# Padding rows of the last token tile in the routing phase of a hybrid attention and mixture-of-experts layer

A Trainium2 kernel in raw Bass, reviewed for correctness before it was run.

## The reference

~~~python
import jax, jax.numpy as jnp
from jax import lax
import numpy as np
D_MODEL = 1024
BATCH = 1
SEQ = 1024
DEPTH = 1
DEC_BATCH = 8
DEC_SEQ = 4
PAST_LEN = 2048
PAGE_SIZE = 128
N_HEADS = 8
N_KV_HEADS = 2
HEAD_DIM = 64
Q_GROUP = N_HEADS // N_KV_HEADS
WINDOW = 128
ATTN_WIDTH = N_HEADS * HEAD_DIM
KV_WIDTH = N_KV_HEADS * HEAD_DIM
SGU_GROUPS = 4
SGU_WIDTH = D_MODEL // 2
SGU_GROUP_DIM = SGU_WIDTH // SGU_GROUPS
CHUNK = 128
N_GROUPS = 4
EXPERTS_PER_GROUP = 4
N_EXPERTS = N_GROUPS * EXPERTS_PER_GROUP
TOP_K = 2
D_EXPERT = 256
D_IN = ATTN_WIDTH + 2 * KV_WIDTH + 2 * SGU_WIDTH + 2 * D_MODEL
EPS = 1e-6
NEG_INF = -1e30
kernel_name = "hybrid_swa_sink_sgu_hmoe_step"
def rms_norm(x, g):
    xf = x.astype(jnp.float32)
    y = xf * lax.rsqrt(jnp.mean(xf * xf, axis=-1, keepdims=True) + EPS)
    return (y * g.astype(jnp.float32)).astype(x.dtype)
def layer_norm(x, g, b):
    xf = x.astype(jnp.float32)
    mu = jnp.mean(xf, axis=-1, keepdims=True)
    xc = xf - mu
    y = xc * lax.rsqrt(jnp.mean(xc * xc, axis=-1, keepdims=True) + EPS)
    return (y * g.astype(jnp.float32) + b.astype(jnp.float32)).astype(x.dtype)
def input_branches(x, norm1_g, w_in, q_norm_g, k_norm_g, ln_v_g, ln_v_b):
    b, s = x.shape[0], x.shape[1]
    h = rms_norm(x, norm1_g)
    z = jnp.einsum("bsd,de->bse", h, w_in)
    widths = [ATTN_WIDTH, KV_WIDTH, KV_WIDTH, SGU_WIDTH, SGU_WIDTH, D_MODEL]
    cuts = [int(c) for c in np.cumsum(widths)]
    q, k, v, u, vs, ga, gb = jnp.split(z, cuts, axis=-1)
    q = rms_norm(q.reshape(b, s, N_KV_HEADS, Q_GROUP, HEAD_DIM), q_norm_g)
    k = rms_norm(k.reshape(b, s, N_KV_HEADS, HEAD_DIM), k_norm_g)
    v = v.reshape(b, s, N_KV_HEADS, HEAD_DIM)
    u = jax.nn.gelu(u)
    vs = layer_norm(jax.nn.gelu(vs), ln_v_g, ln_v_b).reshape(b, s, SGU_GROUPS, SGU_GROUP_DIM)
    return q, k, v, u, vs, ga, gb
def window_mask(n_q, n_s):
    t = jnp.arange(n_q)[:, None]
    s = jnp.arange(n_s)[None, :]
    return (s > t) & (s <= t + WINDOW)
def sink_probs(scores, mask, sinks):
    sc = jnp.where(mask, scores, NEG_INF)
    sink = sinks.astype(jnp.float32).reshape(N_KV_HEADS, Q_GROUP, 1, 1)
    m = jnp.maximum(jnp.max(sc, axis=-1, keepdims=True), sink)
    p = jnp.exp(sc - m)
    denom = jnp.sum(p, axis=-1, keepdims=True) + jnp.exp(sink - m)
    return p / denom
def attn_prompt(q, k, v, sinks):
    b, s = q.shape[0], q.shape[1]
    nb = s // WINDOW
    qb = q.reshape(b, nb, WINDOW, N_KV_HEADS, Q_GROUP, HEAD_DIM)
    kb = k.reshape(b, nb, WINDOW, N_KV_HEADS, HEAD_DIM)
    vb = v.reshape(b, nb, WINDOW, N_KV_HEADS, HEAD_DIM)
    pad = ((0, 0), (1, 0), (0, 0), (0, 0), (0, 0))
    kk = jnp.concatenate([jnp.pad(kb, pad)[:, :-1], kb], axis=2)
    vv = jnp.concatenate([jnp.pad(vb, pad)[:, :-1], vb], axis=2)
    scores = jnp.einsum("bnqkgd,bnskd->bnkgqs", qb, kk,
                        preferred_element_type=jnp.float32) * (HEAD_DIM ** -0.5)
    blk_ok = (jnp.arange(nb)[:, None] > 0) | (jnp.arange(2 * WINDOW)[None, :] >= WINDOW)
    mask = window_mask(WINDOW, 2 * WINDOW)[None, None, :, :] & blk_ok.reshape(nb, 1, 1, 2 * WINDOW)[None]
    mask = mask.reshape(1, nb, 1, 1, WINDOW, 2 * WINDOW)
    p = sink_probs(scores, mask, sinks).astype(vv.dtype)
    o = jnp.einsum("bnkgqs,bnskd->bnqkgd", p, vv).reshape(b, s, ATTN_WIDTH)
    return o, k[:, s - WINDOW:], v[:, s - WINDOW:]
def attn_sample(q, k, v, k_buf, v_buf, sinks):
    b, t = q.shape[0], q.shape[1]
    kk = jnp.concatenate([k_buf, k], axis=1)
    vv = jnp.concatenate([v_buf, v], axis=1)
    scores = jnp.einsum("btkgd,bskd->bkgts", q, kk,
                        preferred_element_type=jnp.float32) * (HEAD_DIM ** -0.5)
    mask = window_mask(t, WINDOW + t)
    p = sink_probs(scores, mask, sinks).astype(vv.dtype)
    o = jnp.einsum("bkgts,bskd->btkgd", p, vv).reshape(b, t, ATTN_WIDTH)
    return o, kk[:, t:], vv[:, t:]
def causal_spatial(w_spatial):
    return w_spatial * jnp.tril(jnp.ones((CHUNK, CHUNK), w_spatial.dtype))[None]
def sgu_prompt(u, vs, w_spatial, b_spatial):
    b, s = u.shape[0], u.shape[1]
    nc = s // CHUNK
    vc = vs.reshape(b, nc, CHUNK, SGU_GROUPS, SGU_GROUP_DIM)
    mixed = jnp.einsum("hij,bnjhc->bnihc", causal_spatial(w_spatial), vc) + b_spatial.T[:, :, None]
    return u * mixed.reshape(b, s, SGU_WIDTH)
def sgu_sample(u, vs, w_spatial, b_spatial):
    b, t = u.shape[0], u.shape[1]
    w = causal_spatial(w_spatial)[:, :t, :t]
    mixed = jnp.einsum("hij,bjhc->bihc", w, vs) + b_spatial[:, :t].T[:, :, None]
    return u * mixed.reshape(b, t, SGU_WIDTH), vs
def merge_branches(oa, ob, ga, gb, w_branch_a, w_branch_b, w_out):
    ya = jnp.einsum("bse,ed->bsd", oa, w_branch_a)
    yb = jnp.einsum("bse,ed->bsd", ob, w_branch_b)
    h = jax.nn.sigmoid(ga) * ya + jax.nn.sigmoid(gb) * yb
    return jnp.einsum("bsd,de->bse", h, w_out)
def hier_moe(h, w_rg, b_rg, w_re, b_re, w_gate, w_up, w_down):
    n = h.shape[0]
    gl = (h @ w_rg + b_rg).astype(jnp.float32)
    gidx = jnp.argmax(gl, axis=-1)
    gw = jnp.take_along_axis(jax.nn.softmax(gl, axis=-1), gidx[:, None], axis=1)
    el = (h @ w_re + b_re).astype(jnp.float32).reshape(n, N_GROUPS, EXPERTS_PER_GROUP)
    el_sel = jnp.take_along_axis(el, gidx[:, None, None], axis=1)[:, 0]
    top_l, top_i = lax.top_k(el_sel, TOP_K)
    top_w = jax.nn.softmax(top_l, axis=-1) * gw
    eidx = gidx[:, None] * EXPERTS_PER_GROUP + top_i
    combine = jnp.sum(jax.nn.one_hot(eidx, N_EXPERTS, dtype=jnp.float32) * top_w[..., None], axis=1)
    a = jnp.einsum("nd,edf->nef", h, w_gate)
    bu = jnp.einsum("nd,edf->nef", h, w_up)
    hid = jax.nn.silu(a) * bu * combine[..., None].astype(h.dtype)
    return jnp.einsum("nef,efd->nd", hid, w_down)
def moe_ffn(x, norm2_g, w_rg, b_rg, w_re, b_re, w_gate, w_up, w_down):
    h = rms_norm(x, norm2_g).reshape(-1, D_MODEL)
    return hier_moe(h, w_rg, b_rg, w_re, b_re, w_gate, w_up, w_down).reshape(x.shape)
def setup_inputs(seed: int = 0) -> dict:
    key = jax.random.key(seed)
    ks = jax.random.split(key, 26)
    def nrm(k, shape, scale):
        return jax.random.normal(k, shape, jnp.float32) * scale
    cache_shape = (DEPTH, DEC_BATCH, WINDOW, N_KV_HEADS, HEAD_DIM)
    return {
        "x_prompt": nrm(ks[0], (BATCH, SEQ, D_MODEL), 1.0),
        "x_sample": nrm(ks[1], (DEC_BATCH, DEC_SEQ, D_MODEL), 1.0),
        "cache_k_win": nrm(ks[2], cache_shape, 1.0),
        "cache_v_win": nrm(ks[3], cache_shape, 1.0),
        "norm1_g": 1.0 + nrm(ks[4], (DEPTH, D_MODEL), 0.02),
        "w_in": nrm(ks[5], (DEPTH, D_MODEL, D_IN), D_MODEL ** -0.5),
        "q_norm_g": 1.0 + nrm(ks[6], (DEPTH, HEAD_DIM), 0.02),
        "k_norm_g": 1.0 + nrm(ks[7], (DEPTH, HEAD_DIM), 0.02),
        "attn_sinks": nrm(ks[8], (DEPTH, N_HEADS), 0.5),
        "ln_v_g": 1.0 + nrm(ks[9], (DEPTH, SGU_WIDTH), 0.02),
        "ln_v_b": nrm(ks[10], (DEPTH, SGU_WIDTH), 0.02),
        "w_spatial": nrm(ks[11], (DEPTH, SGU_GROUPS, CHUNK, CHUNK), 0.5 * CHUNK ** -0.5),
        "b_spatial": 1.0 + nrm(ks[12], (DEPTH, SGU_GROUPS, CHUNK), 0.1),
        "w_branch_a": nrm(ks[13], (DEPTH, ATTN_WIDTH, D_MODEL), ATTN_WIDTH ** -0.5),
        "w_branch_b": nrm(ks[14], (DEPTH, SGU_WIDTH, D_MODEL), SGU_WIDTH ** -0.5),
        "w_out": nrm(ks[15], (DEPTH, D_MODEL, D_MODEL), D_MODEL ** -0.5),
        "norm2_g": 1.0 + nrm(ks[16], (DEPTH, D_MODEL), 0.02),
        "w_router_group": nrm(ks[17], (DEPTH, D_MODEL, N_GROUPS), D_MODEL ** -0.5),
        "b_router_group": nrm(ks[18], (DEPTH, N_GROUPS), 0.01),
        "w_router_expert": nrm(ks[19], (DEPTH, D_MODEL, N_EXPERTS), D_MODEL ** -0.5),
        "b_router_expert": nrm(ks[20], (DEPTH, N_EXPERTS), 0.01),
        "w_exp_gate": nrm(ks[21], (DEPTH, N_EXPERTS, D_MODEL, D_EXPERT), D_MODEL ** -0.5),
        "w_exp_up": nrm(ks[22], (DEPTH, N_EXPERTS, D_MODEL, D_EXPERT), D_MODEL ** -0.5),
        "w_exp_down": nrm(ks[23], (DEPTH, N_EXPERTS, D_EXPERT, D_MODEL), D_EXPERT ** -0.5),
    }
def reference(x_prompt, x_sample, cache_k_win, cache_v_win, norm1_g, w_in, q_norm_g, k_norm_g,
              attn_sinks, ln_v_g, ln_v_b, w_spatial, b_spatial, w_branch_a, w_branch_b, w_out,
              norm2_g, w_router_group, b_router_group, w_router_expert, b_router_expert,
              w_exp_gate, w_exp_up, w_exp_down):
    yp, ys = x_prompt, x_sample
    kp_list, vp_list, ks_list, vs_list, sgu_list = [], [], [], [], []
    for l in range(DEPTH):
        q, k, v, u, vsg, ga, gb = input_branches(yp, norm1_g[l], w_in[l], q_norm_g[l], k_norm_g[l],
                                                 ln_v_g[l], ln_v_b[l])
        oa, k_new, v_new = attn_prompt(q, k, v, attn_sinks[l])
        ob = sgu_prompt(u, vsg, w_spatial[l], b_spatial[l])
        yp = yp + merge_branches(oa, ob, ga, gb, w_branch_a[l], w_branch_b[l], w_out[l])
        yp = yp + moe_ffn(yp, norm2_g[l], w_router_group[l], b_router_group[l], w_router_expert[l],
                          b_router_expert[l], w_exp_gate[l], w_exp_up[l], w_exp_down[l])
        kp_list.append(k_new)
        vp_list.append(v_new)
        q, k, v, u, vsg, ga, gb = input_branches(ys, norm1_g[l], w_in[l], q_norm_g[l], k_norm_g[l],
                                                 ln_v_g[l], ln_v_b[l])
        oa, k_buf, v_buf = attn_sample(q, k, v, cache_k_win[l], cache_v_win[l], attn_sinks[l])
        ob, v_open = sgu_sample(u, vsg, w_spatial[l], b_spatial[l])
        ys = ys + merge_branches(oa, ob, ga, gb, w_branch_a[l], w_branch_b[l], w_out[l])
        ys = ys + moe_ffn(ys, norm2_g[l], w_router_group[l], b_router_group[l], w_router_expert[l],
                          b_router_expert[l], w_exp_gate[l], w_exp_up[l], w_exp_down[l])
        ks_list.append(k_buf)
        vs_list.append(v_buf)
        sgu_list.append(v_open)
    new_k_prompt = jnp.stack(kp_list)
    new_v_prompt = jnp.stack(vp_list)
    new_k_sample = jnp.stack(ks_list)
    new_v_sample = jnp.stack(vs_list)
    new_vsgu_sample = jnp.stack(sgu_list)
    return (yp, ys, new_k_prompt, new_v_prompt, new_k_sample, new_v_sample, new_vsgu_sample)
_drawn_inputs = setup_inputs
def setup_inputs(seed=0):
    import zlib
    import numpy as np
    out = dict(_drawn_inputs(seed))
    spreads = {}
    factors = {'q_norm_g': 7.52,
     'k_norm_g': 2.701,
     'attn_sinks': 64.0,
     'ln_v_g': 24.016,
     'ln_v_b': 22.647,
     'b_router_group': 3.91,
     'b_router_expert': 12.592,
     'norm2_g': 3.42}
    for name, (base, spread) in spreads.items():
        noise = np.random.default_rng([zlib.crc32(name.encode()), seed]).standard_normal(out[name].shape)
        drawn = base * np.exp(spread * noise) if base else spread * noise
        out[name] = __import__('jax').numpy.asarray(drawn.astype(out[name].dtype))
    for name, factor in factors.items():
        out[name] = (out[name] * factor).astype(out[name].dtype)
    return out
~~~

## The kernel before

This version gave wrong values:

~~~text
output 0 (1, 1024, 1024): relative error 6.766e-01 (under 2e-2 is asked for); farthest at (0, 16, 559): -556.0844116210938 for -5.9193596839904785
output 1 (8, 4, 1024): relative error 2.225e-06 (under 2e-2 is asked for); farthest at (4, 3, 673): 13.29409122467041 for 13.294187545776367
output 2 (1, 1, 128, 2, 64): relative error 4.388e-07 (under 2e-2 is asked for); farthest at (0, 0, 31, 1, 28): -1.9503192901611328 for -1.9503289461135864
output 3 (1, 1, 128, 2, 64): relative error 4.949e-07 (under 2e-2 is asked for); farthest at (0, 0, 12, 0, 49): -1.405838966369629 for -1.405835747718811
output 4 (1, 8, 128, 2, 64): relative error 1.950e-07 (under 2e-2 is asked for); farthest at (0, 3, 126, 0, 5): 8.880413055419922 for 8.880407333374023
output 5 (1, 8, 128, 2, 64): relative error 8.421e-08 (under 2e-2 is asked for); farthest at (0, 0, 126, 0, 49): 3.3036346435546875 for 3.30363130569458
output 6 (1, 8, 4, 4, 128): relative error 5.951e-07 (under 2e-2 is asked for); farthest at (0, 5, 2, 2, 13): 22.45360565185547 for 22.453458786010742
~~~

Parts that the change does not touch are left out, as marked.

~~~python
from contextlib import ExitStack
import concourse.bass as bass
from concourse import mybir
F32 = mybir.dt.float32
F32R = mybir.dt.float32r
I32 = mybir.dt.int32
ALU = mybir.AluOpType
ACT = mybir.ActivationFunctionType
AX_X = mybir.AxisListType.X
P = 128
D = 1024
KD = D // P
SEQ = 1024
DEC_B, DEC_T = 8, 4
NS = DEC_B * DEC_T
NTOK = SEQ + NS
PT = SEQ // P
NT = PT + 1
HEADS, KV, G, HD = 8, 2, 4, 64
AW = HEADS * HD
KVW = KV * HD
QKV = AW + 2 * KVW
WIN = 128
SG = 4
SW = 512
KE = AW // P
OFF_VS = QKV + SW
OFF_GA = QKV + 2 * SW
OFF_GB = OFF_GA + D
TC = NTOK // 3
NG, EPG = 4, 4
NE = NG * EPG
NR = NG + NE
DE = 256
EPS = 1e-6
NEG = -1e30
SLOT = 128
NSTEP = (2 * NTOK + NE * (SLOT - 1)) // SLOT
NSTEP += NSTEP % 2
FAR = 1 << 20
DMA = 16
def rows(t):
    return P if t < PT else NS
def toks(t):
    return slice(t * P, t * P + rows(t))
# ... lines 46 to 74 left out
def attention_phase(nc, io, keep, psum):
    ident, hT, oaT = keep["ident"], (keep["hT_hi"], keep["hT_lo"]), (keep["oaT_hi"], keep["oaT_lo"])
    NP = QKV // P
    w_src = io["w_in"][0].rearrange("(k p) c -> p k c", p=P)
    used = []
    with ExitStack() as ctx:
        def sb(name, shape, dt=F32):
            return ctx.enter_context(nc.sbuf_tensor(name, shape, dt))
        def sem(name):
            used.append(ctx.enter_context(nc.semaphore(name)))
# ... lines 85 to 118 left out
        k_out = sb("k_out", [P, KV, HD])
        s_mask = sb("s_mask", [P, DEC_B * WIN + NS])
        s_sinks = sb("s_sinks", [P, KV])
        s_scores = sp_sb[:, :, :, :].rearrange("p a g s -> p (a g s)")[:, 0:DEC_B * WIN + NS]
        v_cache = w_raw[:, 0]
        k_cache = x_in[:, 0, :].rearrange("p (b c) -> p b c", b=DEC_B)
# ... lines 125 to 153 left out
        N_CONST = 7 + G * KV
# ... lines 155 to 339 left out
        def _(pe):
# ... lines 341 to 442 left out
            for kv in range(KV):
# ... lines 444 to 447 left out
                for c in range(2):
                    pe.matmul(bank(psum, 2 + c), q_all, kT_cache[head, c * 512:(c + 1) * 512], start=True, stop=True)
                pe.matmul(bank(psum, 1)[:, 0:NS], q_all, kT[head, PT, 0:NS], start=True, stop=True).then_inc(ss_made, 1)
                pe.wait_ge(sp_made, kv + 1)
                if kv == 1:
                    pe.wait_ge(spT_copied, 1)
                for b in range(DEC_B):
                    pe.transpose(bank(psum, 6 + b // 4)[:, (b % 4) * P:(b % 4 + 1) * P],
                                 s_scores[:, b * WIN:(b + 1) * WIN], ident[:, :])
                pe.transpose(bank(psum, 0)[0:NS, 0:P], s_scores[:, DEC_B * WIN:], ident[:, :]).then_inc(spT_made, 1)
                pe.wait_ge(spT_copied, kv + 1)
                if kv == 1:
                    pe.wait_ge(so_copied, 1)
                for b in range(DEC_B):
                    pe.matmul(bank(psum, 5)[:, 0:HD], pT_s[:, b, :], v_cache[:, b, kv * HD:(kv + 1) * HD],
                              start=b == 0, stop=False)
                pe.matmul(bank(psum, 5)[:, 0:HD], pT_n[0:NS, :], v_ring[0:NS, PT % 3, kv * HD:(kv + 1) * HD],
                          start=False, stop=True).then_inc(so_made, 1)
            pe.wait_ge(so_copied, 2)
            flat = o_sb[:, :, :, :].rearrange("p k g d -> p (k g d)")
            for c in range(KE):
                mm = pe.transpose(bank(psum, 4)[:, c * P:c * P + NS], flat[0:NS, c * P:(c + 1) * P], ident[0:NS, 0:NS])
            mm.then_inc(oT_made, 1)
        @block.vector
        def _(dve):
# ... lines 473 to 592 left out
            for kv in range(KV):
# ... lines 594 to 596 left out
                for c in range(2):
                    part = slice(c * 512, (c + 1) * 512)
                    dve.tensor_tensor(s_scores[:, part], bank(psum, 2 + c), s_mask[:, part], ALU.add)
                step.did(dve.tensor_tensor(s_scores[:, DEC_B * WIN:], bank(psum, 1)[:, 0:NS], s_mask[:, DEC_B * WIN:],
                                           ALU.add))
                step.did(dve.tensor_reduce(top[:, 0:1], s_scores, AX_X, ALU.max))
# ... lines 603 to 614 left out
                for half in range(2):
                    dve.tensor_copy(pT_s[:, 4 * half:4 * half + 4, :].rearrange("p b c -> p (b c)"), bank(psum, 6 + half))
                dve.tensor_copy(pT_n[0:NS, :], bank(psum, 0)[0:NS, 0:P]).then_inc(spT_copied, 1)
                dve.wait_ge(so_made, kv + 1)
                for g in range(G):
                    q = slice(32 * g, 32 * g + 32)
                    ins = dve.tensor_scalar(o_sb[0:NS, kv, g, :], bank(psum, 5)[q, 0:HD], rden[q, 0:1], None, ALU.mult)
                ins.then_inc(so_copied, 1)
            oa_low(PT)
# ... lines 624 to 629 left out
def sgu_values_phase(nc, io, keep, psum):
    ident, hT, mixT = keep["ident"], (keep["hT_hi"], keep["hT_lo"]), keep["mixT"]
    NP = SW // P
    w_src = io["w_in"][0].rearrange("(k p) c -> p k c", p=P)
    with ExitStack() as ctx:
        def sb(name, shape, dt=F32):
            return ctx.enter_context(nc.sbuf_tensor(name, shape, dt))
        def sem(name):
            return keep["semaphores"].enter_context(nc.semaphore("v_" + name))
# ... lines 639 to 650 left out
        w_mixT = sb("w_mixT", [P, SG, P])
        w_mixT_s = sb("w_mixT_s", [NS, SG, NS])
        b_mix = sb("b_mix", [P, SG, P])
        b_mix_s = sb("b_mix_s", [P, SG, NS])
        const_in, zeroed, blocks_in = sem("const_in"), sem("zeroed"), sem("blocks_in")
        w_in = [sem("w_in_even"), sem("w_in_odd")]
# ... lines 657 to 662 left out
        N_CONST = 4 + DEC_B
        block = ctx.enter_context(nc.Block())
        @block.sync
        def _(sp):
# ... lines 667 to 678 left out
            sp.wait_ge(vs_made, NT)
            sp.dma_start(io["new_vs"].rearrange("a b t g c -> (a b t) (g c)"), vs[0:NS, PT % 2, :]).then_inc(vs_stored, DMA)
            sp.wait_ge(vs_stored, DMA)
        @block.gpsimd
        def _(pool):
# ... lines 684 to 689 left out
            pool.affine_select(out=w_mixT_s[:, :, :], in_=w_mixT_s[:, :, :], compare_op=ALU.is_ge, fill=0.0, base=0,
                               pattern=[[0, SG], [1, NS]], channel_multiplier=-1).then_inc(mix_ready, 1)
            pool.wait_ge(zeroed, 2)
            pool.wait_ge(const_in, DMA * N_CONST)
# ... lines 694 to 777 left out
def sgu_gate_phase(nc, io, keep, psum):
    hT, mixT, obT = (keep["hT_hi"], keep["hT_lo"]), keep["mixT"], (keep["obT_hi"], keep["obT_lo"])
    w_src = io["w_in"][0].rearrange("(k p) c -> p k c", p=P)
    with ExitStack() as ctx:
        def sb(name, shape, dt=F32):
            return ctx.enter_context(nc.sbuf_tensor(name, shape, dt))
        def sem(name):
            return keep["semaphores"].enter_context(nc.semaphore("u_" + name))
# ... lines 786 to 860 left out
def gates_phase(nc, io, keep, psum):
    hT = (keep["hT_hi"], keep["hT_lo"])
    branch = ((keep["oaT_hi"], keep["oaT_lo"]), (keep["obT_hi"], keep["obT_lo"]))
    KB = KD + KE
    w_gate = io["w_in"][0].rearrange("(k p) c -> p k c", p=P)
    w_branch = [io[n][0].rearrange("(k p) c -> p k c", p=P) for n in ("w_branch_a", "w_branch_b")]
    with ExitStack() as ctx:
        def sb(name, shape, dt=F32):
            return ctx.enter_context(nc.sbuf_tensor(name, shape, dt))
        def sem(name):
            return keep["semaphores"].enter_context(nc.semaphore("g_" + name))
# ... lines 872 to 975 left out
def merge_phase(nc, io, keep, psum):
# ... lines 977 to 979 left out
    with ExitStack() as ctx:
        def sb(name, shape, dt=F32):
            return ctx.enter_context(nc.sbuf_tensor(name, shape, dt))
        def sem(name):
            return keep["semaphores"].enter_context(nc.semaphore("m_" + name))
# ... lines 985 to 1002 left out
        BANKS = ((0, 0, 4), (1, 4, 8), (2, 8, NT))
# ... lines 1004 to 1018 left out
        def _(pool):
            def load(d, j):
# ... lines 1021 to 1024 left out
                pool.dma_start(x_in[:, j, 0:PT], x_p[:, :, bass.ds(d * P, P)]).then_inc(x_in_done[j], DMA)
                pool.dma_start(x_in[0:NS, j, PT], io["x"][SEQ:NTOK, bass.ds(d * P, P)]).then_inc(x_in_done[j], DMA)
            over_chunks(pool, load)
        @block.scalar
# ... lines 1029 to 1100 left out
        def _(dve):
# ... lines 1102 to 1117 left out
            def step(d, j):
# ... lines 1119 to 1124 left out
                    part = slice(t0 * P, min(t1 * P, NTOK))
                    ins = dve.tensor_tensor(yT[:, j, part], bank(psum, 2 + b)[:, 0:part.stop - part.start], wT[:, j, part], ALU.add)
                ins.then_inc(yT_made.sem, 1)
                back_made.wait(dve, d)
                dve.tensor_copy(y[0:NS, PT:NT, bass.ds(d * P, P)], bank(psum, 7)[0:NS, 0:P].unsqueeze(1))
                y_rest.wait(dve, d - 1)
                sums = bank(psum, 7)[:, P:P + NT * NR].rearrange("p (t r) -> p t r", r=NR)
                dve.tensor_tensor(lg[:, 0:PT, :], lg[:, 0:PT, :], sums[:, 0:PT], ALU.add)
                dve.tensor_tensor(lg[0:NS, PT, :], lg[0:NS, PT, :], sums[0:NS, PT], ALU.add).then_inc(y_rest.sem, 1)
            over_chunks(dve, step)
def routing_phase(nc, io, keep, psum):
    ident, y, lg = keep["ident"], keep["y"], keep["lg"]
    slot_w, gather_at, scatter_at, step_expert = keep["slot_w"], keep["gather_at"], keep["scatter_at"], keep["step_expert"]
    with ExitStack() as ctx:
        def sb(name, shape, dt=F32):
            return ctx.enter_context(nc.sbuf_tensor("r_" + name, shape, dt))
        def sem(name):
            return keep["semaphores"].enter_context(nc.semaphore("r_" + name))
        hn = sb("hn", [P, 3, D])
        g2 = sb("g2", [P, D])
        bias = sb("bias", [P, NR])
        zeros = sb("zeros", [P, D])
        yss = sb("yss", [P, NT])
        r2 = sb("r2", [P, NT])
        minus_half = sb("minus_half", [P, NT])
        logits = sb("logits", [P, NT, NR])
        g_top = sb("g_top", [P, NT])
        g_exp = sb("g_exp", [P, NT, NG])
        g_sum = sb("g_sum", [P, NT])
        g_pick = sb("g_pick", [P, NT, NG])
        eq = sb("eq", [P, NT, EPG])
        pr_top = sb("pr_top", [P, NT])
        prio = sb("prio", [P, EPG])
        sel4 = sb("sel4", [P, NT, NG, EPG])
        e_sel = sb("e_sel", [P, NT, EPG])
        e_top = sb("e_top", [P, 2, NT])
        e_pick = sb("e_pick", [P, 2, NT, EPG])
        wts = sb("wts", [P, 2, NT])
        ratio = sb("ratio", [P, NT])
        chosen = sb("chosen", [P, 2, NT, NE])
        both = sb("both", [P, NT + 1, NE])
        before = sb("before", [P, NT + 1, NE])
        lower = sb("lower", [P, P])
        ones = sb("ones", [P, P])
        place = sb("place", [P, NT, NE])
        limits = sb("limits", [P, NT])
        over = sb("over", [P, NE, NT])
        steps_of = sb("steps_of", [P, NE])
        step_end = sb("step_end", [P, NE])
        picked = sb("picked", [P, NT, NE])
        slot = sb("slot", [P, 2, NT])
        slot_i = sb("slot_i", [P, 2, NT], I32)
        slot_hi_i = sb("slot_hi_i", [P, 2, NT], I32)
        slot_lo_i = sb("slot_lo_i", [P, 2, NT], I32)
        slot_hi = sb("slot_hi", [P, 2, NT])
        slot_lo = sb("slot_lo", [P, 2, NT])
        slots = sb("slots", [P, P])
        steps = sb("steps", [P, NSTEP])
        number = sb("number", [P, NT])
        in_slot = sb("in_slot", [P, 4, P])
        in_step = sb("in_step", [P, 4, 2, NSTEP])
        found = sb("found", [P, 2, NSTEP])
        empty = sb("empty", [P, NSTEP])
        spare = sb("spare", [P, 1])
        where = sb("where", [P, NSTEP])
        ended = sb("ended", [P, NSTEP, NE])
        expert_f = sb("expert_f", [P, NSTEP])
        slots_i = sb("slots_i", [P, P], I32)
        const_in, consts, stored = sem("const_in"), sem("consts"), sem("stored")
        hn_stored = [sem(f"hn_stored_{b}") for b in range(3)]
        dve_step, squared, meaned, rooted, hn_made = (sem("dve_step"), sem("squared"), sem("meaned"), sem("rooted"),
                                                      sem("hn_made"))
        g_shifted, g_exped, e_shifted, e_exped = sem("g_shifted"), sem("g_exped"), sem("e_shifted"), sem("e_exped")
        sums_ready, sums_made, pair_made, pair_used, found_made = (sem("sums_ready"), sem("sums_made"), sem("pair_made"),
                                                                   sem("pair_used"), sem("found_made"))
        sq_done = sem("sq_done")
        block = ctx.enter_context(nc.Block())
        @block.sync
        def _(sp):
            for t in range(NT):
                sp.dma_start(io["y"][toks(t), :], y[0:rows(t), t, :]).then_inc(stored, DMA)
            sp.wait_ge(consts, 1)
            sp.dma_start(io["y"][NTOK:NTOK + SLOT, :], zeros[:, :]).then_inc(stored, DMA)
            for t in range(NT):
                sp.wait_ge(hn_made, t + 1)
                sp.dma_start(io["hn"][toks(t), :], hn[0:rows(t), t % 3, :]).then_inc(hn_stored[t % 3], DMA)
            sp.wait_ge(stored, DMA * (NT + 1))
            for b in range(3):
                sp.wait_ge(hn_stored[b], DMA * 3)
        @block.gpsimd
        def _(pool):
            pool.memset(zeros[:, :], 0.0).then_inc(consts, 1)
            pool.memset(minus_half[:, :], -0.5).then_inc(consts, 1)
            pool.memset(ones[:, :], 1.0).then_inc(consts, 1)
            pool.memset(lower[:, :], 1.0).then_inc(consts, 1)
            pool.wait_ge(consts, 4)
            pool.affine_select(out=lower[:, :], in_=lower[:, :], compare_op=ALU.is_ge, fill=0.0, base=-1,
                               pattern=[[1, P]], channel_multiplier=-1).then_inc(consts, 1)
            kw = dict(allow_small_or_imprecise_dtypes=True)
            pool.iota(prio[:, :], [[-1, EPG]], base=EPG, channel_multiplier=0, **kw).then_inc(consts, 1)
            pool.iota(limits[:, :], [[SLOT, NT]], base=0, channel_multiplier=0, **kw).then_inc(consts, 1)
            pool.iota(slots[:, :], [[1, P]], base=0, channel_multiplier=0, **kw).then_inc(consts, 1)
            pool.iota(steps[:, :], [[1, NSTEP]], base=0, channel_multiplier=0, **kw).then_inc(consts, 1)
            pool.iota(number[:, :], [[P, NT]], base=1, channel_multiplier=1, **kw).then_inc(consts, 1)
            pool.iota(spare[:, :], [[1, 1]], base=NTOK + 1, channel_multiplier=1, **kw).then_inc(consts, 1)
            pool.wait_ge(meaned, 1)
            pool.tensor_tensor(r2[:, :], yss[:, :], minus_half[:, :], ALU.pow).then_inc(rooted, 1)
        @block.scalar
        def _(act):
            act.dma_start(g2[:, :], io["norm2_g"][0].partition_broadcast(P)).then_inc(const_in, DMA)
            act.dma_start(bias[:, 0:NG], io["b_router_group"][0].partition_broadcast(P)).then_inc(const_in, DMA)
            act.dma_start(bias[:, NG:], io["b_router_expert"][0].partition_broadcast(P)).then_inc(const_in, DMA)
            for t in range(NT):
                if t >= 3:
                    act.wait_ge(squared, t - 2)
                act.activation(hn[:, t % 3, :], y[:, t, :], ACT.Square, accum_out=yss[:, t:t + 1]).then_inc(squared, 1)
            act.wait_ge(g_shifted, 1)
            act.activation(g_exp[:, :, :], g_exp[:, :, :], ACT.Exp).then_inc(g_exped, 1)
            act.wait_ge(e_shifted, 1)
            act.activation(ratio[:, :], ratio[:, :], ACT.Exp).then_inc(e_exped, 1)
        @block.tensor
        def _(pe):
            pe.wait_ge(sums_ready, 1)
            width = (NT + 1) * NE
            flat = [a[:, :, :].rearrange("p t e -> p (t e)") for a in (both, before)]
            pe.matmul(bank(psum, 0)[:, 0:width], lower[:, :], flat[0], start=True, stop=False)
            pe.matmul(bank(psum, 0)[:, 0:width], ones[:, :], flat[1], start=False, stop=True).then_inc(sums_made, 1)
            for n in range(2 * NT):
                pe.wait_ge(pair_made, n + 1)
                pe.matmul(bank(psum, 1)[:, 0:2 * NSTEP], in_slot[:, n % 4, :],
                          in_step[:, n % 4, :, :].rearrange("p a s -> p (a s)"), start=n == 0,
                          stop=n == 2 * NT - 1).then_inc(pair_used, 1)
        @block.vector
        def _(dve):
            step = Step(dve, dve_step)
            did = step.did
            def tt(out, a, b, op):
                did(dve.tensor_tensor(out, a, b, op))
            def over_last(a, n):
                return a.unsqueeze(2).broadcast_to([P, NT, n])
            def first_top(out, values, top):
                tt(out, values, over_last(top, EPG), ALU.is_equal)
                tt(eq[:, :, :], out, prio[:, :].unsqueeze(1).broadcast_to([P, NT, EPG]), ALU.mult)
                did(dve.tensor_reduce(pr_top[:, :], eq[:, :, :], AX_X, ALU.max))
                tt(out, eq[:, :, :], over_last(pr_top[:, :], EPG), ALU.is_equal)
            dve.wait_ge(squared, NT)
            dve.tensor_scalar(yss[:, :], yss[:, :], 1.0 / D, EPS, ALU.mult, ALU.add).then_inc(meaned, 1)
            dve.wait_ge(const_in, DMA * 3)
            dve.wait_ge(consts, 11)
            dve.wait_ge(rooted, 1)
            tt(logits[:, :, :], lg[:, :, :], over_last(r2[:, :], NR), ALU.mult)
            tt(logits[:, :, :], logits[:, :, :], bias[:, :].unsqueeze(1).broadcast_to([P, NT, NR]), ALU.add)
            gl = logits[:, :, 0:NG]
            el = logits[:, :, NG:].rearrange("p t (g e) -> p t g e", g=NG)
            did(dve.tensor_reduce(g_top[:, :], gl, AX_X, ALU.max))
            dve.tensor_tensor(g_exp[:, :, :], gl, over_last(g_top[:, :], NG), ALU.subtract).then_inc(g_shifted, 1)
            first_top(g_pick[:, :, :], gl, g_top[:, :])
            tt(sel4[:, :, :, :], el, g_pick[:, :, :].unsqueeze(3).broadcast_to([P, NT, NG, EPG]), ALU.mult)
            did(dve.tensor_reduce(e_sel[:, :, :], sel4[:, :, :, :].rearrange("p t g e -> p t e g"), AX_X, ALU.add))
            for n in range(2):
                did(dve.tensor_reduce(e_top[:, n, :], e_sel[:, :, :], AX_X, ALU.max))
                first_top(e_pick[:, n, :, :], e_sel[:, :, :], e_top[:, n, :])
                if n == 0:
                    did(dve.scalar_tensor_tensor(e_sel[:, :, :], e_pick[:, 0, :, :], NEG, e_sel[:, :, :], ALU.mult, ALU.add))
            dve.tensor_tensor(ratio[:, :], e_top[:, 1, :], e_top[:, 0, :], ALU.subtract).then_inc(e_shifted, 1)
            for n in range(2):
                tt(chosen[:, n, :, :].rearrange("p t (g e) -> p t g e", g=NG),
                   g_pick[:, :, :].unsqueeze(3).broadcast_to([P, NT, NG, EPG]),
                   e_pick[:, n, :, :].unsqueeze(2).broadcast_to([P, NT, NG, EPG]), ALU.mult)
            for q in range(NS, P, 32):
                did(dve.memset(chosen[q:q + 32, :, PT, :], 0.0))
                did(dve.memset(number[q:q + 32, PT:NT], 0.0))
            did(dve.memset(both[:, NT, :], 0.0))
            tt(both[:, 0:NT, :], chosen[:, 0, :, :], chosen[:, 1, :, :], ALU.add)
            did(dve.memset(before[:, 0, :], 0.0))
            for t in range(NT - 1):
                tt(before[:, t + 1, :], before[:, t, :], both[:, t, :], ALU.add)
            dve.tensor_tensor(before[:, NT, :], before[:, NT - 1, :], both[:, NT - 1, :], ALU.add).then_inc(sums_ready, 1)
            dve.wait_ge(g_exped, 1)
            did(dve.tensor_reduce(g_sum[:, :], g_exp[:, :, :], AX_X, ALU.add))
            dve.wait_ge(e_exped, 1)
            did(dve.tensor_scalar(wts[:, 0, :], ratio[:, :], 1.0, None, ALU.add))
            tt(wts[:, 0, :], wts[:, 0, :], g_sum[:, :], ALU.mult)
            did(dve.reciprocal(wts[:, 0, :], wts[:, 0, :]))
            tt(wts[:, 1, :], wts[:, 0, :], ratio[:, :], ALU.mult)
            dve.wait_ge(sums_made, 1)
            sums = bank(psum, 0)[:, 0:(NT + 1) * NE].rearrange("p (t e) -> p t e", e=NE)
            did(dve.tensor_copy(place[:, :, :], sums[:, 0:NT, :]))
            did(dve.tensor_copy(step_end[:, :], sums[:, NT, :]))
            tt(over[:, :, :], step_end[:, :].unsqueeze(2).broadcast_to([P, NE, NT]),
               limits[:, :].unsqueeze(1).broadcast_to([P, NE, NT]), ALU.is_gt)
            did(dve.tensor_reduce(steps_of[:, :], over[:, :, :], AX_X, ALU.add))
            did(dve.tensor_tensor_scan(step_end[:, :], ones[:, 0:NE], steps_of[:, :], 0.0, ALU.mult, ALU.add))
            tt(steps_of[:, :], step_end[:, :], steps_of[:, :], ALU.subtract)
            did(dve.tensor_scalar(steps_of[:, :], steps_of[:, :], float(SLOT), None, ALU.mult))
            tt(place[:, :, :], place[:, :, :], steps_of[:, :].unsqueeze(1).broadcast_to([P, NT, NE]), ALU.add)
            for n in range(2):
                tt(picked[:, :, :], place[:, :, :], chosen[:, n, :, :], ALU.mult)
                did(dve.tensor_reduce(slot[:, n, :], picked[:, :, :], AX_X, ALU.add))
            did(dve.tensor_copy(slot_i[:, :, :], slot[:, :, :]))
            did(dve.tensor_scalar(slot_hi_i[:, :, :], slot_i[:, :, :], SLOT.bit_length() - 1, None, ALU.logical_shift_right))
            did(dve.tensor_scalar(slot_lo_i[:, :, :], slot_i[:, :, :], SLOT - 1, None, ALU.bitwise_and))
            did(dve.tensor_copy(slot_hi[:, :, :], slot_hi_i[:, :, :]))
            did(dve.tensor_copy(slot_lo[:, :, :], slot_lo_i[:, :, :]))
            for n in range(2 * NT):
                t, c = n // 2, n % 2
                if n >= 4:
                    dve.wait_ge(pair_used, n - 3)
                dve.tensor_scalar(in_slot[:, n % 4, :], slots[:, :], slot_lo[:, c, t:t + 1], None, ALU.is_equal)
                for v, value in enumerate((number[:, t:t + 1], wts[:, c, t:t + 1])):
                    ins = dve.tensor_scalar(in_step[:, n % 4, v, :], steps[:, :], slot_hi[:, c, t:t + 1], value,
                                            ALU.is_equal, ALU.mult)
                ins.then_inc(pair_made, 1)
            tt(ended[:, :, :], step_end[:, :].unsqueeze(1).broadcast_to([P, NSTEP, NE]),
               steps[:, :].unsqueeze(2).broadcast_to([P, NSTEP, NE]), ALU.is_le)
            did(dve.tensor_reduce(expert_f[:, :], ended[:, :, :], AX_X, ALU.add))
            did(dve.tensor_scalar(expert_f[:, :], expert_f[:, :], float(NE - 1), None, ALU.min))
            did(dve.tensor_copy(step_expert[:, :], expert_f[:, :]))
            dve.wait_ge(pair_used, 2 * NT)
            did(dve.tensor_copy(found[:, :, :].rearrange("p a s -> p (a s)"), bank(psum, 1)[:, 0:2 * NSTEP]))
            did(dve.tensor_copy(slot_w[:, :], found[:, 1, :]))
            did(dve.tensor_scalar(where[:, :], found[:, 0, :], -1.0, 0.0, ALU.add, ALU.max))
            did(dve.tensor_copy(gather_at[:, :], where[:, :]))
            did(dve.tensor_scalar(empty[:, :], found[:, 0, :], 0.0, spare[:, 0:1], ALU.is_equal, ALU.mult))
            tt(empty[:, :], empty[:, :], found[:, 0, :], ALU.add)
            did(dve.tensor_scalar(empty[:, :], empty[:, :], -1.0, None, ALU.add))
            did(dve.tensor_copy(scatter_at[:, :], empty[:, :]))
            for t in range(NT):
                n = rows(t)
                if t >= 3:
                    dve.wait_ge(hn_stored[t % 3], DMA * (t // 3))
                dve.scalar_tensor_tensor(hn[0:n, t % 3, :], y[0:n, t, :], r2[0:n, t:t + 1], g2[0:n, :], ALU.mult,
                                         ALU.mult).then_inc(hn_made, 1)
def experts_phase(nc, io, keep, psum):
    ident = keep["ident"]
    slot_w, gather_at, scatter_at, step_expert = keep["slot_w"], keep["gather_at"], keep["scatter_at"], keep["step_expert"]
    w_gate = io["w_exp_gate"][0].rearrange("e (k p) f -> p e k f", p=P)
    w_up = io["w_exp_up"][0].rearrange("e (k p) f -> p e k f", p=P)
    w_down = io["w_exp_down"][0].rearrange("e (k p) d -> p e k d", p=P)
    KF = DE // P
    HD2 = D // 2
    with ExitStack() as ctx:
        def sb(name, shape, dt=F32):
            return ctx.enter_context(nc.sbuf_tensor("x_" + name, shape, dt))
        def sem(name):
            return keep["semaphores"].enter_context(nc.semaphore("x_" + name))
        gu_raw = sb("gu_raw", [P, 2, KD, 2, DE])
        gu_hi = sb("gu_hi", [P, 2, KD, 2, DE], F32R)
        gu_lo = sb("gu_lo", [P, 2, KD, 2, DE], F32R)
        dn_raw = sb("dn_raw", [P, 2, KF, D])
        dn_hi = sb("dn_hi", [P, 2, KF, D], F32R)
        dn_lo = sb("dn_lo", [P, 2, KF, D], F32R)
        at = sb("at", [P, 2, 2], I32)
        xg = sb("xg", [P, 2, D])
        xT_hi = sb("xT_hi", [P, 2, KD, P], F32R)
        xT_lo = sb("xT_lo", [P, 2, KD, P], F32R)
        silu = sb("silu", [P, DE])
        hid = sb("hid", [P, DE])
        hidT_hi = sb("hidT_hi", [P, KF, P], F32R)
        hidT_lo = sb("hidT_lo", [P, KF, P], F32R)
        out = sb("out", [P, 2, D])
        gu_in, dn_in = [sem("gu_in_0"), sem("gu_in_1")], [sem("dn_in_0"), sem("dn_in_1")]
        gathered, added = [sem("gathered_0"), sem("gathered_1")], sem("added")
        passed = sem("passed")
        gu_hi_made, gu_lo_made = Flow(sem("gu_hi_made")), Flow(sem("gu_lo_made"))
        dn_hi_made, dn_lo_made = Flow(sem("dn_hi_made")), Flow(sem("dn_lo_made"))
        at_made, xT_made, xT_hi_made, xT_lo_made = Flow(sem("at_made")), Flow(sem("xT_made")), Flow(sem("xT_hi_made")), Flow(sem("xT_lo_made"))
        up_made, silu_made, hid_made = Flow(sem("up_made")), Flow(sem("silu_made")), Flow(sem("hid_made"))
        hidT_made, hidT_hi_made, hidT_lo_made = Flow(sem("hidT_made")), Flow(sem("hidT_hi_made")), Flow(sem("hidT_lo_made"))
        down_made, out_made, at_copied = Flow(sem("down_made")), Flow(sem("out_made")), Flow(sem("at_copied"))
        add_turn = Flow(sem("add_turn"))
        block = ctx.enter_context(nc.Block())
        def over_steps(eng, step):
            step(0, 0)
            with eng.Fori(0, NSTEP // 2 - 1) as i:
                step(2 * i + 1, 1)
                step(2 * i + 2, 0)
            step(NSTEP - 1, 1)
        def first(s):
            return isinstance(s, int) and s == 0
        def last(s):
            return isinstance(s, int) and s == NSTEP - 1
        def times(s, j, per=DMA):
            return (s - j) * (per // 2) + per
        @block.sync
        def _(sp):
            def load(s, j):
                e = sp.value_load(step_expert[0:1, bass.ds(s, 1)], min_val=0, max_val=NE - 1)
                gu_hi_made.wait(sp, s - 2)
                gu_lo_made.wait(sp, s - 2)
                sp.dma_start(gu_raw[:, j, :, 0, :].unsqueeze(1), w_gate[:, bass.ds(e, 1)]).then_inc(gu_in[j], DMA)
                sp.dma_start(gu_raw[:, j, :, 1, :].unsqueeze(1), w_up[:, bass.ds(e, 1)]).then_inc(gu_in[j], DMA)
                dn_hi_made.wait(sp, s - 2)
                dn_lo_made.wait(sp, s - 2)
                sp.dma_start(dn_raw[:, j].unsqueeze(1), w_down[:, bass.ds(e, 1)]).then_inc(dn_in[j], DMA)
            over_steps(sp, load)
        @block.gpsimd
        def _(pool):
            at_made.begin(pool)
            dn_lo_made.begin(pool)
            def gather(s, j):
                xT_made.wait(pool, s - 2)
                pool.tensor_copy(at[:, j, 0:1], gather_at[:, bass.ds(s, 1)]).then_inc(at_made.sem, 1)
                at_made.wait_alone(pool, s, passed)
                pool.indirect_dma_start(xg[:, j, :], None, io["hn"], bass.IndirectOffsetOnAxis(at[:, j, 0:1], 0)).then_inc(gathered[j], DMA)
            def scatter(s, j):
                out_made.wait(pool, s)
                pool.tensor_copy(at[:, j, 1:2], scatter_at[:, bass.ds(s, 1)]).then_inc(at_copied.sem, 1)
                at_copied.wait(pool, s)
                if not first(s):
                    pool.wait_ge(added, s * DMA)
                pool.sem_inc(add_turn.sem, 1)
                pool.indirect_dma_start(io["y"], bass.IndirectOffsetOnAxis(at[:, j, 1:2], 0), out[:, j, :], None,
                                        compute_op=ALU.add).then_inc(added, DMA)
            at_copied.begin(pool)
            add_turn.begin(pool)
            def step(s, j):
                gather(s, j)
                dn_hi_made.wait(pool, s)
                down_made.wait(pool, s - 2)
                pool.tensor_tensor(dn_lo[:, j], dn_raw[:, j], dn_hi[:, j].bitcast(F32), ALU.subtract).then_inc(dn_lo_made.sem, 1)
                if not first(s):
                    scatter(s - 1, 1 - j)
            over_steps(pool, step)
            scatter(NSTEP - 1, 1)
            pool.wait_ge(added, DMA * NSTEP)
        @block.scalar
        def _(act):
            for f in (gu_hi_made, dn_hi_made, xT_hi_made, silu_made, hidT_hi_made):
                f.begin(act)
            def weights(s, j):
                act.wait_ge(gu_in[j], times(s, j, 2 * DMA))
                up_made.wait(act, s - 2)
                act.activation(gu_hi[:, j].rearrange("p k a f -> p (k a f)"), gu_raw[:, j].rearrange("p k a f -> p (k a f)"),
                               ACT.Copy).then_inc(gu_hi_made.sem, 1)
                act.wait_ge(dn_in[j], times(s, j))
                down_made.wait(act, s - 2)
                act.activation(dn_hi[:, j].rearrange("p k d -> p (k d)"), dn_raw[:, j].rearrange("p k d -> p (k d)"),
                               ACT.Copy).then_inc(dn_hi_made.sem, 1)
            def token_parts(s, j):
                xT_made.wait(act, s)
                up_made.wait(act, s - 2)
                for half in range(2):
                    ins = act.activation(xT_hi[:, j, 4 * half:4 * half + 4, :].rearrange("p k c -> p (k c)"),
                                         bank(psum, half), ACT.Copy)
                ins.then_inc(xT_hi_made.sem, 1)
            def hidden_parts(s):
                hidT_made.wait(act, s)
                down_made.wait(act, s - 1)
                act.activation(hidT_hi[:, :, :].rearrange("p k c -> p (k c)"), bank(psum, 4)[:, 0:DE], ACT.Copy).then_inc(hidT_hi_made.sem, 1)
            def step(s, j):
                token_parts(s, j)
                if not first(s):
                    hidden_parts(s - 1)
                if not last(s):
                    weights(s + 1, 1 - j)
                up_made.wait(act, s)
                hid_made.wait(act, s - 1)
                act.activation(silu[:, :], bank(psum, 2 + j)[:, 0:DE], ACT.Silu).then_inc(silu_made.sem, 1)
            weights(0, 0)
            over_steps(act, step)
            hidden_parts(NSTEP - 1)
        @block.tensor
        def _(pe):
            for f in (xT_made, up_made, hidT_made, down_made):
                f.begin(pe)
            def hidden_turn(s):
                hid_made.wait(pe, s)
                hidT_lo_made.wait(pe, s - 1)
                for f in range(KF):
                    mm = pe.transpose(bank(psum, 4)[:, f * P:(f + 1) * P], hid[:, f * P:(f + 1) * P], ident[:, :])
# ... lines 1496 to 1570 left out
def hybrid_layer(nc, io):
    with ExitStack() as ctx:
        def sb(stack, name, shape, dt=F32):
            return stack.enter_context(nc.sbuf_tensor(name, shape, dt))
        ctx.enter_context(nc.allow_non_contiguous_dma(reason="small per-row constants"))
        psum = ctx.enter_context(nc.psum_tensor("psum", [P, 8, 512], F32))
# ... lines 1577 to 1598 left out
_INS = ["cache_k_win", "cache_v_win", "norm1_g", "w_in", "q_norm_g", "k_norm_g", "attn_sinks", "ln_v_g", "ln_v_b",
        "w_spatial", "b_spatial", "w_branch_a", "w_branch_b", "w_out", "norm2_g", "w_router_group", "b_router_group",
        "w_router_expert", "b_router_expert", "w_exp_gate", "w_exp_up", "w_exp_down"]
_OUTS = {"y": (NTOK + SLOT, D), "new_k_p": (1, 1, WIN, KV, HD), "new_v_p": (1, 1, WIN, KV, HD),
         "new_k_s": (1, DEC_B, WIN, KV, HD), "new_v_s": (1, DEC_B, WIN, KV, HD),
         "new_vs": (1, DEC_B, DEC_T, SG, SW // SG)}
def kernel(**inputs):
# ... lines 1606 to 1609 left out
    arrays = {"in_x": np.concatenate([np.asarray(inputs["x_prompt"]).reshape(SEQ, D),
                                      np.asarray(inputs["x_sample"]).reshape(NS, D)])}
    for name in _INS:
        arrays["in_" + name] = np.ascontiguousarray(inputs[name])
    short = {"cache_k_win": "cache_k", "cache_v_win": "cache_v"}
    io = {}
    for name, a in arrays.items():
        t = nc.dram_tensor(name, a.shape, mybir.dt.from_np(a.dtype), kind="ExternalInput").ap()
        io[short.get(name[3:], name[3:])] = t
    for name, shape in _OUTS.items():
        io[name] = nc.dram_tensor("out_" + name, shape, F32, kind="ExternalOutput").ap()
    io["h2T"] = nc.dram_tensor("h2T_rows", (P, KD, NTOK), F32, kind="Internal").ap()
    io["hn"] = nc.dram_tensor("hn_rows", (NTOK, D), F32, kind="Internal").ap()
# ... lines 1623 to 1628 left out
~~~

## The change

The routing phase turns per-token expert choices into a slot table by summing one-hot matmuls over nine token tiles, the last of which holds only 32 real tokens. The change clears the combine weights of the 96 unused partitions of that tile on the Vector engine, beside the existing clears of `chosen` and `number`. Those partitions then add nothing to either the token numbers or the weights that the slot table collects.

~~~diff
--- before.py
+++ after.py
@@ -1306,8 +1306,10 @@
             did(dve.tensor_scalar(wts[:, 0, :], ratio[:, :], 1.0, None, ALU.add))
             tt(wts[:, 0, :], wts[:, 0, :], g_sum[:, :], ALU.mult)
             did(dve.reciprocal(wts[:, 0, :], wts[:, 0, :]))
             tt(wts[:, 1, :], wts[:, 0, :], ratio[:, :], ALU.mult)
+            for q in range(NS, P, 32):
+                did(dve.memset(wts[q:q + 32, :, PT:NT], 0.0))
             dve.wait_ge(sums_made, 1)
             sums = bank(psum, 0)[:, 0:(NT + 1) * NE].rearrange("p (t e) -> p t e", e=NE)
             did(dve.tensor_copy(place[:, :, :], sums[:, 0:NT, :]))
             did(dve.tensor_copy(step_end[:, :], sums[:, NT, :]))
~~~

## The check

The check is the build for the chip, then a run in the instruction-level simulator with its race detector on. The run must end, and the outputs must be finite and agree with the reference within bounds. The ways it can end:

A. it passes
B. a data race: two accesses to the same memory (SBUF, PSUM or DRAM) that nothing orders, a PSUM bank conflict among them
C. a semaphore race: a wait that different increments can meet, or an increment or clear that is not ordered with a wait and can change what the wait sees
D. deadlock or hang: instructions wait on each other for ever, whether the build finds the cycle, the simulator stops, or the run times out
E. NaN or inf turns up in an output or on the way
F. wrong values: finite, but they differ from the reference by more than the check allows
G. a read of memory that was never written or still holds another tile's data, or an access out of bounds
H. the build refuses the kernel: no space, an operand or instruction that the hardware rules do not allow, or a check of the builder such as low-precision accumulation
I. the chip stops the program with an error

## The review, before the run

**What the old version did wrong.** With `NS = 32` and `PT = 8`, partitions 32 to 127 of tile 8 are padding. `chosen` is zeroed there, so `picked` and `slot` are 0, hence `slot_lo = 0` and `slot_hi = 0`. Each padding row therefore raises `in_slot[q, 0]` and `in_step[q, v, 0]`. `number` was zeroed, so the token number stayed right. `wts` was not, so slot 0 of step 0 received the weights of 96 rows, over both choices.

**Does that explain the whole error?** If padding logits are about the bias, which is small for the groups, `g_sum` is near 4. Then `wts[0] + wts[1] = 1/g_sum`, about 0.25, and the excess weight is about 24. With `norm2_g` near 3.42 an expert output has a deviation near 8, and its largest of 1024 columns is near 25. The product is about 600, against a seen difference of 550 at row 16.

One row with this error has norm 24 · 8 · 32, about 6000. The whole output has norm about 1024 · 8.5, about 8700, so the ratio is near 0.7 against the reported 0.677. A single prompt row, the first token of the first used expert, accounts for the failure. The sample rows agree to 2e-6 and go through the same routing and experts.

**Coverage of the new clears.** `range(NS, P, 32)` gives 32, 64 and 96. The slice `wts[q:q + 32, :, PT:NT]` is [32, 2, 1], so both choices in column 8 are covered. Real rows 0 to 31 and tiles 0 to 7 are untouched. Start partitions and counts match the existing `number[q:q + 32, PT:NT]` clears, which already built.

**Ordering.** `wts` is written and read on the Vector engine only. The last earlier write is `tt(wts[:, 1, :], ...)`, issued through `did`; the clears come after it and go through `did` too. The reader is `dve.tensor_scalar(in_step[:, n % 4, v, :], ...)` with `value = wts[:, c, t:t + 1]`, many steps later. A clear placed before the reciprocal would have been overwritten; this one comes after both final writes.

**Semaphores.** Three more increments fall on `dve_step`, which `Step` counts in straight-line Python with no dynamic loop. No other engine shown waits on it. `sums_made`, `pair_made` (18) and `pair_used` (18) are unchanged. The Tensor engine does not need the clears to signal anything: it sees `in_step` only after `pair_made`.

**Buffer reuse.** `in_slot` and `in_step` have four copies; `pair_used >= n - 3` frees copy `n % 4`. This is unchanged.

**Slot table after the change.** Padding rows contribute 1 · 0 to both halves of `found`. Empty slots get weight 0, gather row 0, and scatter to `NTOK + p`, unique inside the extra `SLOT` rows. `NSTEP = 4144 // 128 = 32`, which covers the worst sum of rounded-up expert counts. The PSUM output is 64 columns in bank 1.

**Uninitialised reads and numerics.** The clears read nothing. Padding `wts` was finite before, since the old outputs were finite. Token numbers up to 1056 are exact in fp32.

**Hardware rules.** A memset has no inputs, so the rule about two SBUF inputs in different quadrants does not apply. No new SBUF space is used.

**Least trusted place.** A second, smaller prompt error could be hidden behind row 16, such as a routing tie decided differently from the reference. One flipped group could reach about 2e-2 by itself. At errors near 1e-6 in the logits, such a tie among 1024 tokens is unlikely, and the padding arithmetic already fills the reported error.

Chances: A 0.93, B 0.01, C 0.01, D 0.005, E 0.005, F 0.03, G 0.005, H 0.004, I 0.001.

Forecast: A.

## The result

The version passed the check.

## Why

The two runs differ only in three memsets, so they decide the matter. Without them, output 0 had relative error 6.766e-01 and the other six outputs were at 2.225e-06 or below. With them, the version passed.

**Why the clears repair it.** `chosen` is zero on partitions 32 to 127 of tile 8, so `picked`, `slot`, `slot_hi` and `slot_lo` are 0 there. Zero is also a valid address: slot 0 of step 0. Padding rows therefore take part in the matmuls at that address, and, with the one-hot rows and the index left as they are, only a zero `value` makes them harmless. The token half had `number[q:q + 32, PT:NT]` cleared; the weight half did not. Pairs 16 and 17 (n // 2 = 8) added 96 rows of weights to one entry of `found[:, 1, :]`, and so to `slot_w`. Both halves now receive zeros.

**Which token suffered.** Slot 0 of step 0 holds the first token of the first used expert. A wrong weight there spoils one row of `y`, which fits the farthest point in row 16 and the clean sample output. The printout gives only the farthest element, so that row 16 alone was wrong is an inference.

**Place of the clears.** They follow `tt(wts[:, 1, :], wts[:, 0, :], ratio[:, :], ALU.mult)`, the last write of `wts`. Put just before `did(dve.reciprocal(wts[:, 0, :], wts[:, 0, :]))`, a zero in choice 0 would become inf. In `in_step`, inf times a false comparison would then give NaN in the other steps. Put before the first write, the clears would be overwritten and the old error would return. Neither was run.

**Extent.** `range(NS, P, 32)` gives 32, 64 and 96. `wts[q:q + 32, :, PT:NT]` takes both choices of column 8 and no other column. Clearing choice 0 alone would have left the padding weight of choice 1 in slot 0 (not run). A start of 0 would have wiped the 32 sample tokens' weights (not run).

**Order.** Writer and reader are both on the Vector engine. The reader takes `wts[:, c, t:t + 1]` as a [P, 1] scalar operand, the kind of same-engine read that the Trainium skill's "VectorE: DVE Perf Modes" reports as stale on hardware when nothing separates it from its producer. Here the clears pass through `did`, and many later `did` steps lie between. The body of `Step` is left out, so its exact wait cannot be quoted; the run under the race detector shows no fault.

**Counts.** `pair_made` and `pair_used` still reach 2 · 9 = 18. `sums_made` is untouched, and `dve_step` gains three increments in straight-line code.

**Empty slots.** They have weight 0 and scatter to `NTOK + p`, with p at most 127, inside the extra `SLOT` rows.

The evidence does not settle the size of each padding weight. That depends on `lg` and `y` in the unused rows, whose writers are partly left out. The final error figures of the passing run are not printed.

## On a chip

`ACT.Exp` feeds `wts` through `g_exp` and `ratio`. The Trainium skill's "ScalarE: Activation LUTs" gives at most 187 ULP for exp over [-10,10], computed from the tables, which is small beside the 2e-2 bound; the inputs here are at most 0. No chip run is shown.

## The review in hindsight

The review was right, and the deciding step was tracing zeroed `chosen` rows to "`slot_lo = 0` and `slot_hi = 0`". It saw that the old code had protected `number` but not `wts`. It then checked that the clears came after both final writes and before the read in `in_step`.

It also asked whether this one cause filled the whole old error, which is the right question about a repair. The estimate of about 600 against a seen 550 is fair support.

The second estimate is weaker. "The whole output has norm about 1024 · 8.5" gives no source for the 8.5, and the tool text does not define its relative error. The closeness of 0.7 to 0.677 should therefore not carry weight. The remark that a clear before the reciprocal "would have been overwritten" is true but incomplete: for choice 0, a clear placed just before the reciprocal would be overwritten with inf.

## What to carry to other kernels

When a one-hot table is built by matmul over padded rows, a zeroed index still names a real entry, so, unless the one-hot row itself is cleared or the index is made to match no entry, every value written through that index must be zero on the padding, not just one of them. Clear such values after their last computation, above all after a reciprocal. In a repair, compare the old error's position and size with what the proposed cause would give, as well as checking that the new lines are ordered.
